# A change to a kernel

A Trainium2 kernel in raw Bass. Each change is traced through the code before it is run; then its result is given, and at the end why.

## The inputs

From the reference program:

~~~python
D_MODEL = 1024
BATCH = 1
SEQ = 512
DEPTH = 2
CHUNK = 64
Q_BLOCK = 128
EPS = 1e-6
D_PLE = 256
D_FF = 2816
A_HEADS = 8
A_KV_HEADS = 2
A_HEAD_DIM = 64
A_WINDOW = 128
A_WINDOW_CHUNKS = A_WINDOW // CHUNK
S5_CH = 256
S5_GROUP = 16
S5_GROUPS = S5_CH // S5_GROUP
S5_STATE = 64
C_HEADS = 8
C_HEAD_DIM = 64
C_Q_RANK = 256
C_KV_RANK = 128
IDX_HEADS = 4
IDX_DIM = 64
TOPK_MAX = 256
D_HEADS = 4
D_HEAD_DIM = 64
EV_WIDTHS = (A_HEADS * A_HEAD_DIM, A_KV_HEADS * A_HEAD_DIM, A_KV_HEADS * A_HEAD_DIM, S5_CH)
EV_IN = A_HEADS * A_HEAD_DIM + 2 * A_KV_HEADS * A_HEAD_DIM + S5_CH
EV_OUT = A_HEADS * A_HEAD_DIM + S5_CH
OD_WIDTHS = (C_Q_RANK, C_KV_RANK, IDX_DIM, IDX_HEADS,
             2 * D_HEADS * D_HEAD_DIM, 2 * D_HEADS * D_HEAD_DIM, 2 * D_HEADS * D_HEAD_DIM)
OD_IN = C_Q_RANK + C_KV_RANK + IDX_DIM + IDX_HEADS + 6 * D_HEADS * D_HEAD_DIM
OD_OUT = C_HEADS * C_HEAD_DIM + 2 * D_HEADS * D_HEAD_DIM
kernel_name = 'hybrid_streaming_encoder'
~~~

The reference program's inputs, by name, type and shape:

~~~text
x: float32 [1, 512, 1024]
p: float32 [2, 1, 512, 256]
norms: float32 [2, 4, 1024]
ffn_w_gate: float32 [2, 2, 1024, 2816]
ffn_w_up: float32 [2, 2, 1024, 2816]
ffn_w_down: float32 [2, 2, 2816, 1024]
ple_w_gate: float32 [2, 1024, 1024]
ple_w_proj: float32 [2, 256, 1024]
ev_w_in: float32 [1, 1024, 1024]
ev_w_out: float32 [1, 768, 1024]
a_sinks: float32 [1, 8]
s5_lam_re: float32 [1, 16, 64]
s5_lam_im: float32 [1, 16, 64]
s5_log_dt: float32 [1, 16]
s5_b_re: float32 [1, 16, 64, 16]
s5_b_im: float32 [1, 16, 64, 16]
s5_c_re: float32 [1, 16, 16, 64]
s5_c_im: float32 [1, 16, 16, 64]
s5_d: float32 [1, 16, 16]
s5_w_glu: float32 [1, 256, 256]
od_w_in: float32 [1, 1024, 1988]
od_w_out: float32 [1, 1024, 1024]
c_q_norm: float32 [1, 256]
c_kv_norm: float32 [1, 128]
c_w_uq: float32 [1, 256, 512]
c_w_uk: float32 [1, 128, 8, 64]
c_w_uv: float32 [1, 128, 8, 64]
c_w_qidx: float32 [1, 256, 256]
d_lam_q1: float32 [1, 64]
d_lam_k1: float32 [1, 64]
d_lam_q2: float32 [1, 64]
d_lam_k2: float32 [1, 64]
d_head_norm: float32 [1, 128]
final_norm: float32 [1024]
~~~

## The kernel

This version passes the check below. Parts that the changes do not touch are left out, as marked.

~~~python
from contextlib import ExitStack
import math
import concourse.bass as bass
from concourse import mybir
F32 = mybir.dt.float32
F32R = mybir.dt.float32r
I32 = mybir.dt.int32
ACT = mybir.ActivationFunctionType
ALU = mybir.AluOpType
AX_X = mybir.AxisListType.X
MULT, ADD, SUB = ALU.mult, ALU.add, ALU.subtract
P = 128
D = 1024
T = 512
FF = 2816
KD = D // P
NF = FF // P
BLOCKS = 8
SLOTS = 4
AHEAD = 2
EPS = 1e-6
GROUP = 4
QB = 128
NQ = T // QB
CH = 64
HD = 64
# ... lines 27 to 29 left out
LOWEST = -3e38
# ... lines 31 to 39 left out
FFN_UP, FFN_DOWN = 2 * NF, NF
EV_IN, EV_OUT, OD_IN, OD_OUT = 8, 6, 16, 8
PLE_ORDER = ("P0", "G0", "G1", "G2", "G3", "G4", "P1", "G5", "G6", "G7")
# ... lines 43 to 49 left out
IDX = 4
CHOOSING = tuple(m for m in range(NQ) if (m + 1) * QB > KEEP)
ROUNDS = KEEP // 8
UNITS = tuple([("d", m, i) for m in range(NQ) for i in range(4)]
              + [("c", m, i) for m in range(NQ) for i in range(HEADS)])
# ... lines 55 to 61 stand in the diff
             + [("q", i, i) for i in range(4)] + [("k", i, i) for i in range(4)]
             + [("v", i, 4 + i) for i in range(4)])
def encoder(nc, A, out):
    with ExitStack() as ctx:
# ... lines 66 to 70 left out
        h, _ = sb("h", [P, KD, T])
        x_hi, at_x = sb("x_hi", [P, KD, T], F32R)
        x_lo, at_x_lo = sb("x_lo", [P, KD, T], F32R)
        act_hi, at_hi = sb("act_hi", [P, NF * T], F32R)
        act_lo, at_lo = sb("act_lo", [P, NF * T], F32R)
# ... lines 76 to 84 left out
        ident, _ = sb("ident", [P, P])
        ones, _ = sb("ones", [P, P])
        minus, _ = sb("minus", [P, 1])
        gains, _ = sb("gains", [P, NORMS, KD])
        eps, _ = sb("eps", [P, 1])
        s5_par, _ = sb("s5_par", [P, 3, S5_J])
        sc, _ = sb("sc", [P, 40, S5_J])
        stat, _ = sb("stat", [P, 8, 16])
# ... lines 93 to 169 left out
        sq_d = over("sq_d", [P, 4, T], free_hi)
# ... lines 171 to 176 left out
        ps = ctx.enter_context(nc.psum_tensor("ps", [P, 8, T], F32))
# ... lines 178 to 183 left out
        h_loaded = [sem(f"h_loaded{i}") for i in range(KD // 2)]
# ... lines 185 to 188 left out
        h_ready = sem("h_ready")
# ... lines 190 to 223 left out
        ev = {n: sem(f"ev_{n}") for n in ("v_turned", "v_ready", "scores", "max", "bias", "exp",
                                          "sink_exp", "den", "recip", "normed", "turned",
                                          "turned_copied", "pv", "hi", "lo")}
        od_s = {n: sem(f"od_{n}") for n in (
# ... lines 228 to 234 stand in the diff
        def turn_of(first, j, i=0):
            return i + (first + j) // SLOTS
        def split_hi(act, first, j, i=0):
            if isinstance(i, int) and first + 4 * i + j >= CHUNKS:
                return
            slot = slot_of(first, j)
            act.wait_ge(raw_loaded[slot], turn_of(first, j, i) * 16 + 16)
            if not isinstance(i, int) or first + 4 * i + j >= SLOTS:
                act.wait_ge(chunk_used, i * 4 + (first + j - SLOTS + 1))
            act.activation(w_hi[:, slot], raw[:, slot], ACT.Copy).then_inc(hi_ready, 1)
        def split_lo(dve, first, j, i=0):
            if isinstance(i, int) and first + 4 * i + j >= CHUNKS:
                return
            slot = slot_of(first, j)
            dve.wait_ge(hi_ready, i * 4 + (first + j + 1))
            dve.tensor_tensor(w_lo[:, slot], raw[:, slot], w_hi[:, slot].bitcast(F32), SUB)\
               .then_inc(split_ready, 1)
        def z_base(n):
# ... lines 253 to 258 stand in the diff
            if n == 0:
                dve.wait_ge(h_loaded[k // 2], 16)
# ... lines 261 to 263 left out
        def reciprocal_root(dve, n):
            dve.wait_ge(std_ready, n + 1)
            dve.reciprocal(rstd[:], std[:]).then_inc(rstd_ready, 1)
# ... lines 267 to 273 stand in the diff
            def up(i, b):
                dve.wait_ge(chunk_used, i * 4 + (first + 2 * b + 2))
# ... lines 276 to 280 left out
            def low(i, b):
                dve.wait_ge(s["act_hi_ready"], i * 2 + (b + 1))
# ... lines 283 to 291 stand in the diff
                split_lo(dve, first, AHEAD + 3, i)
                gate(i, 1)
# ... lines 294 to 299 stand in the diff
                if d < GROUP - 1:
                    dve.wait_ge(tile_done, 3 * (2 * q + group) + d + 1)
                else:
                    dve.wait_ge(chunk_used, first + steps * (group + 1))
                dve.scalar_tensor_tensor(out=h[:, k], in0=ps[:, (4, 0)[group] + d], scalar=scale,
                                         in1=h[:, k], op0=MULT, op1=ADD).then_inc(h_ready, 1)
# ... lines 306 to 309 left out
            if loops > 1:
                with dve.Fori(0, loops, 1) as i:
                    for j in range(4):
                        split_lo(dve, first, AHEAD + j, i)
            else:
                loops = 0
            for j in range(4 * loops, steps):
                split_lo(dve, first, AHEAD + j)
            for j in range(steps):
                split_lo(dve, first, AHEAD + steps + j)
                if j < GROUP:
                    update(j)
                    if j:
# ... lines 323 to 339 stand in the diff
                   .then_inc(ple_term, 1)
# ... lines 341 to 349 stand in the diff
                    dve.tensor_tensor(t1[:, k % 2], ps[:, k % GROUP], rstd[:], MULT)\
                       .then_inc(ple_scaled, 1)
                    finish(k)
            if n + 1 < NORMS - 1:
                for k in range(KD):
                    gained_lo(dve, n + 1, k)
        def scale_tile(dve, n, first, j, bank, dsts):
            dve.wait_ge(chunk_used, first + j + 1)
            for dst, rows in dsts:
# ... lines 359 to 369 stand in the diff
                    s5_decay_dve(dve)
# ... lines 371 to 387 left out
        def cmul(do, temps, o_re, o_im, a_re, a_im, b_re_, b_im_, shape, sign=1):
# ... lines 389 to 399 left out
            if sign < 0:
                do(a, a, b, ADD)
                do(o_im, a, minus[:, 0:1].unsqueeze(2).to_broadcast(shape), MULT)
# ... lines 403 to 509 left out
        def ev_dve(dve):
# ... lines 511 to 515 left out
            def biggest(m):
# ... lines 517 to 524 left out
                dve.tensor_tensor(stat[:, 6 + m % 2, 0:HEADS], stat[:, m % 2, 0:HEADS], sc[:, SINKS],
                                  ADD).then_inc(ev["bias"], 1)
# ... lines 527 to 569 left out
            for m in range(NQ):
                if m + 2 < NQ:
# ... lines 572 to 585 left out
            for t in range(S5_T):
                dve.wait_ge(s5["hi_ready"], t + 1)
                span = slice((4 + t) * T, (5 + t) * T)
# ... lines 589 to 598 stand in the diff
                    dsts = [(ckv[:], whole)]
                elif j == 3:
# ... lines 601 to 605 left out
                if j == 8:
                    dve.wait_ge(od_s["std"], 2)
                    for i in range(2):
                        dve.reciprocal(sm[3 + i][:], sm[3 + i][:]).then_inc(od_s["rstd"], 1)
# ... lines 610 to 614 left out
        def od_dve(dve):
# ... lines 616 to 628 left out
            for b, m in enumerate(CHOOSING):
                keys = (m + 1) * QB
# ... lines 631 to 670 left out
            def mask(u):
                kind, m, hh = UNITS[u]
                keys = (m + 1) * QB
                for s in JOBS_OF[u]:
# ... lines 675 to 679 left out
                    dve.tensor_tensor_reduce(
                        out=sm[s % len(sm)][:, 0:keys], in0=ps[:, s % 3, 0:keys], in1=added,
                        scale=1.0, scalar=LOWEST, op0=ADD, op1=ALU.max,
                        accum_out=job[:, 0, s:s + 1]).then_inc(od_s["masked"], 1)
                for s in JOBS_OF[u]:
                    dve.wait_ge(od_s["masked"], s + 1)
                    dve.tensor_scalar(job[:, 1, s:s + 1], job[:, 0, s:s + 1], -SCALE, None, MULT)\
                       .then_inc(od_s["bias"], 1)
            def recip(u):
                for s in JOBS_OF[u]:
                    dve.wait_ge(od_s["exp"], s + 1)
                    dve.reciprocal(job[:, 3, s:s + 1], job[:, 2, s:s + 1]).then_inc(od_s["recip"], 1)
            def combine(u):
                if UNITS[u][0] != "d":
                    return
                keys = (UNITS[u][1] + 1) * QB
# ... lines 696 to 702 left out
            def out_lo(m):
                dve.wait_ge(od_s["c_hi"], m + 1)
                span = [a[:, 0:4 * T].rearrange("p (i t) -> p i t", i=4)[:, :, m * QB:(m + 1) * QB]
# ... lines 706 to 714 left out
            for u in range(len(UNITS)):
# ... lines 716 to 721 left out
                if u + 1 < len(UNITS):
                    combine(u + 1)
# ... lines 724 to 741 stand in the diff
                       .then_inc(od_s["d_lo"], 1)
            out_lo(NQ - 1)
        @block.vector
        def _(dve):
# ... lines 746 to 748 left out
            split_lo(dve, 0, 0)
            for k in range(KD):
                if k == 4:
                    split_lo(dve, 0, 1)
                gained_lo(dve, 0, k)
            ffn_up_dve(dve, 0, 0, STARTS[0])
            down_dve(dve, 1, STARTS[0] + FFN_UP, NF // 2, 0, 0.5,
# ... lines 756 to 760 left out
            down_dve(dve, 3, STARTS[3] + FFN_UP, NF // 2, 2, 0.5, lambda v: embedding_lo(v, 0))
            ple_dve(dve, 0, 3, STARTS[4])
            ffn_up_dve(dve, 2, 4, STARTS[5])
            down_dve(dve, 5, STARTS[5] + FFN_UP, NF // 2, 3, 0.5)
# ... lines 765 to 767 left out
            down_dve(dve, 7, STARTS[8] + FFN_UP, NF // 2, 5, 0.5, lambda v: embedding_lo(v, 1))
            ple_dve(dve, 1, 7, STARTS[9])
            reciprocal_root(dve, 8)
            for k in range(KD):
# ... lines 772 to 774 left out
        def _(sp):
# ... lines 776 to 799 left out
            sp.wait_ge(stored, 16 * KD // 2)
        def sum_squares(pool, n):
            done = SUM_STEPS * n
            for k in range(KD):
                if n == 0:
                    pool.wait_ge(h_loaded[k // 2], 16)
                else:
                    pool.wait_ge(h_ready, tiles_before(n, k))
# ... lines 808 to 835 left out
        def ev_pool(pool):
# ... lines 837 to 848 left out
            for m in range(NQ):
                pool.wait_ge(ev["recip"], m + 1)
                pool.tensor_tensor(prob[:, m % 2], prob[:, m % 2],
                                   stat[:, 4 + m % 2, 0:HEADS].unsqueeze(2)
                                   .to_broadcast([P, HEADS, P]), MULT).then_inc(ev["normed"], 1)
        def load_embedding(pool, layer, segment):
            pool.wait_ge(chunk_used, STARTS[segment + 1] - NF // 2 + 3)
            pool.dma_start(p_raw[:], A["pT"][layer].rearrange("(k p) t -> p k t", p=P))\
                .then_inc(p_loaded, 16)
        def od_pool(pool):
# ... lines 859 to 872 left out
            for u, (kind, m, hh) in enumerate(UNITS):
                s = JOBS_OF[u][0]
                keys = (m + 1) * QB
# ... lines 876 to 878 left out
                if u - NORM_AT in range(4):
                    i = u - NORM_AT
# ... lines 881 to 886 stand in the diff
            pool.memset(ones[:], 1.0).then_inc(const_ready, 1)
            pool.memset(minus[:], -1.0).then_inc(const_ready, 1)
            pool.memset(ident[:], 0.0).then_inc(const_ready, 1)
            pool.wait_ge(const_ready, 4)
            pool.affine_select(out=ident[:], in_=ident[:], compare_op=ALU.not_equal, fill=1.0,
# ... lines 892 to 908 left out
        def root(act, n):
            act.wait_ge(ssq_ready, n + 1)
            act.activation(std[:], ps[:, 3 if n in (3, 7) else 4], ACT.Sqrt, bias=eps[:, 0:1],
                           scale=1.0 / D).then_inc(std_ready, 1)
        def gained_hi(act, n, k):
            if n == 0:
                act.wait_ge(h_loaded[k // 2], 16)
            else:
                act.wait_ge(h_ready, tiles_before(n, k))
            act.activation(x_hi[:, k], h[:, k], ACT.Copy, scale=gains[:, n, k:k + 1])\
# ... lines 919 to 925 stand in the diff
            def product_hi(tile, b):
# ... lines 927 to 942 stand in the diff
            loops = steps // 4
            if loops > 1:
                with act.Fori(0, loops, 1) as i:
                    for j in range(4):
                        split_hi(act, first, AHEAD + j, i)
            else:
                loops = 0
            for j in range(4 * loops, steps):
                split_hi(act, first, AHEAD + j)
            for j in range(steps):
# ... lines 953 to 972 stand in the diff
                act.wait_ge(chunk_used, first + len(PLE_ORDER))
                for k in range(KD):
                    gained_hi(act, n + 1, k)
        def s5_turned_act(act):
            for half in range(4):
                act.wait_ge(tab_pe, half + 1)
                dst = (w_re, w_im)[half // 2]
                act.activation(dst[:, 4 * (half % 2):4 * (half % 2) + 4],
                               ps[:, 4 + half].rearrange("p (j q) -> p j q", j=4), ACT.Copy)\
                   .then_inc(tab_act, 1)
        def s5_taps_act(act):
            act.wait_ge(tab_pe, 5)
            act.activation(taps[:], ps[0:S5_P, 4:8].rearrange("p b (g x) -> p (b g) x", g=4),
                           ACT.Copy).then_inc(tab_taps, 1)
# ... lines 987 to 989 left out
            for s in range(S5_L):
# ... lines 991 to 999 stand in the diff
                                   u_ch[:, j - 2].rearrange("p (c s) -> p s c", s=S5_L), ACT.Copy)\
# ... lines 1001 to 1011 left out
        def ev_act(act):
            def exps(m):
                act.wait_ge(ev["bias"], m + 1)
                if m >= 2:
                    act.wait_ge(ev["turned"], m - 1)
                for hh in range(HEADS):
                    act.activation(prob[:, m % 2, hh],
                                   ps[:, 2 * (m % 2) + hh // 4, (hh % 4) * P:(hh % 4 + 1) * P],
                                   ACT.Exp, bias=stat[:, m % 2, hh:hh + 1], scale=SCALE,
                                   accum_out=stat[:, 2 + m % 2, hh:hh + 1]).then_inc(ev["exp"], 1)
                act.activation(stat[:, 6 + m % 2, 0:HEADS], stat[:, 6 + m % 2, 0:HEADS], ACT.Exp)\
                   .then_inc(ev["sink_exp"], 1)
            def turned(m):
# ... lines 1025 to 1027 left out
                act.activation(prob_t[:, m % 2], ps[:, 4:6].rearrange("p b (h q) -> p (b h) q", h=4),
                               ACT.Copy).then_inc(ev["turned_copied"], 1)
# ... lines 1030 to 1069 left out
            for t in range(S5_T):
                act.wait_ge(s5["prod_done"], t + 1)
                act.activation(act_hi[:, (4 + t) * T:(5 + t) * T], glu[:, t], ACT.Copy)\
                   .then_inc(s5["hi_ready"], 1)
        def block_out(act, kind, m):
# ... lines 1075 to 1077 left out
            if kind == "d":
                act.activation(od[:, :, m * QB:(m + 1) * QB], src, ACT.Copy)\
                   .then_inc(od_s["d_copied"], 1)
            else:
                act.activation(act_hi[:, 0:4 * T].rearrange("p (i t) -> p i t", i=4)
# ... lines 1083 to 1091 stand in the diff
                        act.activation(sm[3 + i][:], ps[:, 5 + i], ACT.Sqrt, bias=eps[:, 0:1],
                                       scale=1.0 / width).then_inc(od_s["std"], 1)
            act.wait_ge(od_s["lam"], 2)
            act.activation(sc[:, LAM, 0:2], sc[:, LAM, 0:2], ACT.Exp).then_inc(od_s["lam"], 1)
            for number, (kind, i, bank) in enumerate(PREP):
                act.wait_ge(od_s["prep"], number + 1)
                if kind == "weight":
                    last = act.activation(stat[:, 6, 0:NQ * IDX], ps[:, bank, 0:NQ * IDX], ACT.Copy,
                                          scale=IDX ** -0.5)
                elif kind == "index":
                    keys = (i // IDX + 1) * QB
                    if i // IDX > CHOOSING[0]:
                        act.wait_ge(od_s["index_step"], i - (CHOOSING[0] + 1) * IDX + 1)
                    last = act.activation(sm[i % IDX][:, 0:keys], ps[:, bank, 0:keys], ACT.Relu,
                                          scale=HD ** -0.5)
                else:
                    dst = {"q_idx": q_idx, "q": q_t, "k": k_t, "v": v_h, "dv": v_d}[kind]
                    last = act.activation(dst[:, i], ps[:, bank], ACT.Copy)
                last.then_inc(od_s["prep_read"], 1)
            def exps(u):
                keys = (UNITS[u][1] + 1) * QB
                for s in JOBS_OF[u]:
                    act.wait_ge(od_s["bias"], s + 1)
                    buf = sm[s % len(sm)][:, 0:keys]
                    act.activation(buf, buf, ACT.Exp, bias=job[:, 1, s:s + 1], scale=SCALE,
                                   accum_out=job[:, 2, s:s + 1]).then_inc(od_s["exp"], 1)
            def turned(u):
                keys = (UNITS[u][1] + 1) * QB
# ... lines 1120 to 1122 left out
                act.activation(pt[:, u % 2, 0:keys], ps[:, 3 + u % 2, 0:keys], ACT.Copy)\
# ... lines 1124 to 1126 left out
            for u, (kind, m, hh) in enumerate(UNITS):
                if u + 2 < len(UNITS):
                    exps(u + 2)
# ... lines 1130 to 1146 stand in the diff
            block_out(act, "c", NQ - 1)
        @block.scalar
        def _(act):
# ... lines 1150 to 1153 left out
            split_hi(act, 0, 0)
            for k in range(KD):
                if k == 4:
                    split_hi(act, 0, 1)
                gained_hi(act, 0, k)
            ffn_up_act(act, 0, 0, STARTS[0])
            down_act(act, 1, STARTS[0] + FFN_UP, NF // 2)
# ... lines 1161 to 1164 left out
            down_act(act, 3, STARTS[3] + FFN_UP, NF // 2, lambda a: embedding_hi(a, 0))
            ple_act(act, 0, 3, STARTS[4])
            ffn_up_act(act, 2, 4, STARTS[5])
            down_act(act, 5, STARTS[5] + FFN_UP, NF // 2)
# ... lines 1169 to 1171 left out
            down_act(act, 7, STARTS[8] + FFN_UP, NF // 2, lambda a: embedding_hi(a, 1))
            ple_act(act, 1, 7, STARTS[9])
            root(act, 8)
        def in_chunk(pe, first, j, bank, i=0, n=None, rhs=(x_hi, x_lo)):
            slot = slot_of(first, j)
            pe.wait_ge(split_ready, i * 4 + (first + j + 1))
            if n:
                pe.wait_ge(h_ready, tiles_before(n, GROUP))
            for k in range(KD):
                if n is not None:
                    pe.wait_ge(x_lo_ready, KD * n + k + 1)
                for part, (w, x) in enumerate(((w_hi, rhs[0]), (w_hi, rhs[1]), (w_lo, rhs[0]))):
                    last = pe.matmul(ps[:, bank], w[:, slot, k], x[:, k],
                                     start=(k == 0 and part == 0), stop=(k == KD - 1 and part == 2))
            last.then_inc(chunk_used, 1)
        def down_chunk(pe, first, j, group, start, stop_, rhs_hi, rhs_lo, i=0, whole=True):
            slot = slot_of(first, j)
            pe.wait_ge(split_ready, i * 4 + (first + j + 1))
            for d in range(GROUP):
                for row in range(2):
                    b = row * GROUP + d
# ... lines 1193 to 1196 left out
                if stop_ and d < GROUP - 1 and whole:
                    last.then_inc(tile_done, 1)
            last.then_inc(chunk_used, 1)
        def squares(pe, n):
            pe.wait_ge(sum_step, SUM_STEPS * (n + 1))
            pe.matmul(ps[:, 3 if n in (3, 7) else 4], ones[:], sumsq[:], start=True, stop=True)\
              .then_inc(ssq_ready, 1)
        def ffn_up_pe(pe, f, n, first):
# ... lines 1205 to 1211 stand in the diff
                    tile = i * 2 + j // 2
                    pe.wait_ge(s["up_scaled"] if j % 2 else s["gate_scaled"], tile - 1)
                    in_chunk(pe, first, j, j, i)
        def down_pe(pe, first, steps, ready):
            for group in range(2):
# ... lines 1217 to 1228 left out
                if steps > 8:
                    with pe.Fori(0, 2, 1) as i:
# ... lines 1231 to 1240 left out
        def ffn_pe(pe, f, n, first):
# ... lines 1242 to 1245 left out
            down_pe(pe, first + FFN_UP, NF // 2, ready)
        def ple_pe(pe, layer, n, first):
            for j, what in enumerate(PLE_ORDER):
                k = int(what[1])
# ... lines 1250 to 1256 stand in the diff
                    pe.wait_ge(split_ready, first + j + 1)
                    for d in range(GROUP):
                        for row in range(2):
                            b = row * GROUP + d
# ... lines 1261 to 1266 left out
                if k == 3:
                    pe.wait_ge(std_ready, n + 1)
# ... lines 1269 to 1282 stand in the diff
        def s5_turn_pe(pe, tile):
            if tile != EV_IN - 2:
# ... lines 1285 to 1287 left out
            for part, ab in enumerate((ab_re, ab_im)):
                for j in range(S5_J):
                    last = pe.transpose(ps[:, 4 + 2 * part + j // 4, (j % 4) * P:(j % 4 + 1) * P],
                                        ab[:, j].rearrange("p q s -> p (q s)"), ident[:])
# ... lines 1292 to 1384 left out
        def gates_pe(pe):
            pe.wait_ge(tab_in, 80)
            pe.wait_ge(s5["gelu_done"], 1)
            pe.wait_ge(ev["exp"], HEADS * NQ)
# ... lines 1389 to 1393 left out
        def od_norms_pe(pe, j):
            if j == 6:
                pe.wait_ge(od_s["sq_step"], 4)
                pe.matmul(ps[:, 5], ones[:], sm[0][:], start=True, stop=True).then_inc(od_s["ssq"], 1)
                pe.matmul(ps[:, 6], ones[:], sm[2][:], start=True, stop=True).then_inc(od_s["ssq"], 1)
        def od_pe(pe):
# ... lines 1400 to 1449 left out
            def turn(u):
# ... lines 1451 to 1458 left out
                for kb in range(m + 1):
                    last = pe.transpose(ps[:, 3 + u % 2, kb * QB:(kb + 1) * QB],
                                        sm[s % len(sm)][:, kb * QB:(kb + 1) * QB], ident[:])
                last.then_inc(od_s["turned"], 1)
            def values(u):
                kind, m, hh = UNITS[u]
                pe.wait_ge(od_s["turned_copied"], u + 1)
                if hh == 0:
                    if kind == "d" and m >= 2:
                        pe.wait_ge(od_s["d_copied"], m - 1)
                    if kind == "c" and m < 2:
                        pe.wait_ge(od_s["d_copied"], NQ - 1 + m)
                    if kind == "c" and m >= 2:
                        pe.wait_ge(od_s["c_lo"], m - 1)
                for kb in range(m + 1):
                    if kind == "d":
                        dst = ps[:, 5 + m % 2, hh * QB:(hh + 1) * QB]
                        lhs = v_d[:, kb, hh * P:(hh + 1) * P]
                    else:
                        rows = slice(HD * (hh % 2), HD * (hh % 2) + HD)
                        dst = ps[rows, 5 + m % 2, (hh // 2) * QB:(hh // 2 + 1) * QB]
                        lhs = v_h[:, kb, hh * HD:(hh + 1) * HD]
                    last = pe.matmul(dst, lhs, pt[:, u % 2, kb * QB:(kb + 1) * QB],
# ... lines 1482 to 1486 left out
            for u in range(len(UNITS)):
# ... lines 1488 to 1491 left out
                    values(u - 1)
# ... lines 1493 to 1502 stand in the diff
            pe.wait_ge(const_ready, 5)
# ... lines 1504 to 1506 left out
            def ev_ready(pe, m):
                if m == 0:
                    pe.wait_ge(ev["lo"], NQ)
# ... lines 1510 to 1519 left out
            def od_ready(pe, m):
                if m == 0:
                    pe.wait_ge(od_s["c_lo"], NQ)
                if m == 2:
                    pe.wait_ge(od_s["d_lo"], 4)
# ... lines 1525 to 1527 left out
            pe.wait_ge(h_ready, tiles_before(8, KD - 1))
# ... lines 1529 to 1532 left out
def _row_pairs(np, w):
    k, m = w.shape
    a = w.reshape(k // (2 * P), 2, P, m // (GROUP * P), GROUP, P).transpose(3, 0, 2, 1, 4, 5)
# ... lines 1536 to 1602 left out
~~~

## The check

Each version is built for the chip and then run in the instruction-level simulator with its race detector on. The run must end, and the outputs must be finite and agree with the reference within bounds. A version can fail by a data race, a semaphore race, a deadlock, NaN or inf, wrong values, a read of memory that it has not written, or a refusal by the build. The simulator fills memory that was never written with NaN and refuses most reads of bytes that still belong to an earlier tile. The race detector takes semaphore waits and drains, with what follows from them, as order. Queue order serves between TensorE's matmuls and transposes, except in the row-tile case below; on another engine it does not order a compute instruction's write after an earlier compute instruction's read, whatever the distance. It also counts as data races, when nothing orders them, two engines on one PSUM bank and 32-partition quadrant, reads included; two matmuls from different row tiles of one tiling mode into one bank and quadrant; and two Pool instructions in which different Q7 cores both read or both write the same 16 partitions, the cores being counted from each operand's start partition. A wait on an engine's compute instruction covers its earlier compute instructions. Most reads of SBUF or PSUM bytes last written under another tensor's name are refused, padding included.

## Change 1, to the kernel above

~~~diff
--- before.py
+++ after.py
@@ -55,7 +55,7 @@
 UNIT_OF = tuple(u for u, (kind, _, _) in enumerate(UNITS) for _ in range(2 if kind == "d" else 1))
 JOBS_OF = tuple(tuple(s for s, v in enumerate(UNIT_OF) if v == u) for u in range(len(UNITS)))
 FIRST_ROUNDS = 12
-NORM_AT = 33
+NORM_AT = 30
 PREP = tuple([("dv", i, 4 + i) for i in range(4)] + [("weight", 0, 0)]
              + [("q_idx", i, 1 + i) for i in range(2)]
              + [("index", m * IDX + i, 4 + i) for m in CHOOSING for i in range(IDX)]
@@ -228,7 +228,7 @@
             "w_loaded", "sq_step", "ssq", "std", "rstd", "latent", "prep", "prep_read", "lam",
             "index_step", "sel_step", "const", "scores", "masked", "bias", "exp",
             "recip", "scaled", "normed", "turned", "turned_copied", "pv", "c_hi", "c_lo", "d_copied",
-            "d_sq", "d_ssq", "d_mean", "d_std", "d_rstd", "d_out", "d_hi", "d_lo")}
+            "d_sq", "d_ssq", "d_std", "d_rstd", "d_diag", "d_spread", "d_out", "d_hi", "d_lo")}
         block = ctx.enter_context(nc.Block())
         def slot_of(first, j):
             return (first + j) % SLOTS
@@ -253,6 +253,7 @@
             return 0 if n == 1 else EV_IN
         def tiles_before(n, k):
             return KD * (n - 1) + k + 1
+        AFTER = 8
         SUM_STEPS = 2 * KD - 1
         def gained_lo(dve, n, k):
             dve.wait_ge(x_hi_ready, KD * n + k + 1)
@@ -267,7 +268,6 @@
             dve.wait_ge(rstd_ready, n + 1)
         def ffn_up_dve(dve, f, n, first):
             s = ffn_sems[f]
-            reciprocal_root(dve, n)
             def gate(i, b):
                 dve.wait_ge(chunk_used, i * 4 + (first + 2 * b + 1))
                 dve.tensor_tensor(t1[:, b], ps[:, 2 * b], rstd[:], MULT).then_inc(s["gate_scaled"], 1)
@@ -283,9 +283,11 @@
                 span = bass.ds((i * 2 + b) * T, T)
                 dve.tensor_tensor(act_lo[:, span], t2[:, b], act_hi[:, span].bitcast(F32), SUB)\
                    .then_inc(s["act_ready"], 1)
-            with dve.Fori(0, NF // 2, 1) as i:
+            def two_tiles(i, peeled=False):
                 split_lo(dve, first, AHEAD, i)
                 split_lo(dve, first, AHEAD + 1, i)
+                if peeled:
+                    reciprocal_root(dve, n)
                 gate(i, 0)
                 split_lo(dve, first, AHEAD + 2, i)
                 up(i, 0)
@@ -294,6 +296,9 @@
                 low(i, 0)
                 up(i, 1)
                 low(i, 1)
+            two_tiles(0, peeled=True)
+            with dve.Fori(1, NF // 2, 1) as i:
+                two_tiles(i)
         def down_dve(dve, n, first, steps, q, scale, after=None, beside=()):
             def update(k):
                 group, d = divmod(k, GROUP)
@@ -323,17 +328,16 @@
                         low(j - 1)
                 elif j - GROUP < len(beside):
                     beside[j - GROUP](dve)
+                if after and j == AFTER:
+                    after(dve)
             for k in range(min(steps, GROUP), KD):
                 update(k)
                 low(k - 1)
-            if after:
-                after(dve)
             low(KD - 1)
         def embedding_lo(dve, layer):
             dve.wait_ge(p_hi_ready, layer + 1)
             dve.tensor_tensor(p_lo[:], p_raw[:], p_hi[:].bitcast(F32), SUB).then_inc(p_ready, 1)
         def ple_dve(dve, layer, n, first):
-            reciprocal_root(dve, n)
             def finish(k):
                 dve.wait_ge(ple_gate, KD * layer + k + 1)
                 dve.tensor_tensor(t2[:, k % 2], ps[:, 4 + k % GROUP], t1[:, k % 2], MULT)\
@@ -341,9 +345,13 @@
                 dve.wait_ge(ple_term, KD * layer + k + 1)
                 dve.tensor_tensor(h[:, k], h[:, k], t2[:, k % 2], ADD).then_inc(h_ready, 1)
             for j, what in enumerate(PLE_ORDER):
-                split_lo(dve, first, AHEAD + j)
+                if what != "G1":
+                    split_lo(dve, first, AHEAD + j)
                 if what[0] == "G":
                     k = int(what[1])
+                    if k == 0:
+                        split_lo(dve, first, AHEAD + j + 1)
+                        reciprocal_root(dve, n)
                     dve.wait_ge(chunk_used, first + j + 1)
                     if k >= GROUP:
                         dve.wait_ge(chunk_used, first + PLE_ORDER.index("P1") + 1)
@@ -359,11 +367,14 @@
                 last = dve.tensor_tensor(dst, ps[rows, bank], rstd[rows], MULT)
             last.then_inc(z_ready, 1)
         def ev_in_dve(dve, n, first):
-            reciprocal_root(dve, n)
             everything = slice(0, P)
             dsts = [u_ch[:, 0], u_ch[:, 1], k_pad[:, CH:], v_pad[:, CH:]] + [zq[:, i] for i in range(4)]
             for j in range(EV_IN):
-                split_lo(dve, first, AHEAD + j)
+                if j != 1:
+                    split_lo(dve, first, AHEAD + j)
+                if j == 0:
+                    split_lo(dve, first, AHEAD + 1)
+                    reciprocal_root(dve, n)
                 scale_tile(dve, n, first, j, j % 4, [(dsts[j], everything)])
                 if j == 0:
                     s5_inputs_dve(dve)
@@ -589,10 +600,13 @@
                 dve.tensor_tensor(act_lo[:, span], glu[:, t], act_hi[:, span].bitcast(F32), SUB)\
                    .then_inc(s5["lo_ready"], 1)
         def od_in_dve(dve, n, first):
-            reciprocal_root(dve, n)
             half, whole = slice(0, HD), slice(0, P)
             for j in range(OD_IN):
-                split_lo(dve, first, AHEAD + j)
+                if j != 1:
+                    split_lo(dve, first, AHEAD + j)
+                if j == 0:
+                    split_lo(dve, first, AHEAD + 1)
+                    reciprocal_root(dve, n)
                 if j < 2:
                     dsts = [(cq[:, j], whole)]
                 elif j == 2:
@@ -724,18 +738,17 @@
                 kind, m, hh = UNITS[u]
                 if kind == "c" and hh == 0 and m:
                     out_lo(m - 1)
-                if u - NORM_AT - 7 in range(4):
-                    i = u - NORM_AT - 7
+                if u == NORM_AT + 6:
                     dve.wait_ge(od_s["d_std"], 1)
-                    dve.reciprocal(sq_d[:, i], sq_d[:, i]).then_inc(od_s["d_rstd"], 1)
+                    dve.reciprocal(stat[:, 5], stat[:, 4]).then_inc(od_s["d_rstd"], 1)
                 if u - NORM_AT - 8 in range(4):
                     i = u - NORM_AT - 8
-                    dve.wait_ge(od_s["d_rstd"], i + 1)
+                    dve.wait_ge(od_s["d_spread"], i + 1)
                     dve.scalar_tensor_tensor(out=od[:, i], in0=od[:, i], scalar=sc[:, LAM, 3:4],
-                                             in1=sq_d[:, i], op0=MULT, op1=MULT)\
+                                             in1=ps[:, 7], op0=MULT, op1=MULT)\
                        .then_inc(od_s["d_out"], 1)
-                if u - NORM_AT - 11 in range(4):
-                    i = u - NORM_AT - 11
+                if u - NORM_AT - 10 in range(4):
+                    i = u - NORM_AT - 10
                     dve.wait_ge(od_s["d_hi"], i + 1)
                     span = slice((4 + i) * T, (5 + i) * T)
                     dve.tensor_tensor(act_lo[:, span], od[:, i], act_hi[:, span].bitcast(F32), SUB)\
@@ -881,6 +894,14 @@
                     pool.wait_ge(od_s["d_copied"], NQ)
                     pool.tensor_tensor(sq_d[:, i], od[:, i], od[:, i], MULT)\
                         .then_inc(od_s["d_sq"], 1)
+                if u - NORM_AT - 7 in range(4):
+                    i = u - NORM_AT - 7
+                    pool.wait_ge(od_s["d_rstd"], 1)
+                    blocks = [P, NQ, QB]
+                    pool.tensor_tensor(sq_d[:, i].rearrange("p (m q) -> p m q", m=NQ),
+                                       ident[:].unsqueeze(1).to_broadcast(blocks),
+                                       stat[:, 5, NQ * i:NQ * i + NQ].unsqueeze(2)
+                                       .to_broadcast(blocks), MULT).then_inc(od_s["d_diag"], 1)
         @block.gpsimd
         def _(pool):
             pool.memset(eps[:], EPS).then_inc(const_ready, 1)
@@ -919,7 +940,6 @@
                .then_inc(x_hi_ready, 1)
         def ffn_up_act(act, f, n, first):
             s = ffn_sems[f]
-            root(act, n)
             def silu(tile, b):
                 act.wait_ge(s["gate_scaled"], tile + 1)
                 act.activation(t1[:, b], t1[:, b], ACT.Silu).then_inc(s["silu_done"], 1)
@@ -927,16 +947,18 @@
                 act.wait_ge(s["prod_done"], tile + 1)
                 act.activation(act_hi[:, bass.ds(tile * T, T)], t2[:, b], ACT.Copy)\
                    .then_inc(s["act_hi_ready"], 1)
-            def two_tiles(i):
+            def two_tiles(i, peeled=False):
                 split_hi(act, first, AHEAD, i)
                 split_hi(act, first, AHEAD + 1, i)
+                if peeled:
+                    root(act, n)
                 silu(i * 2, 0)
                 split_hi(act, first, AHEAD + 2, i)
                 product_hi(i * 2, 0)
                 split_hi(act, first, AHEAD + 3, i)
                 silu(i * 2 + 1, 1)
                 product_hi(i * 2 + 1, 1)
-            two_tiles(0)
+            two_tiles(0, peeled=True)
             with act.Fori(1, NF // 2, 1) as i:
                 two_tiles(i)
         def down_act(act, n, first, steps, after=None):
@@ -953,20 +975,23 @@
                 split_hi(act, first, AHEAD + steps + j)
                 if j < GROUP and n < NORMS - 1:
                     gained_hi(act, n, j)
+                if after and j == AFTER:
+                    after(act)
             if n < NORMS - 1:
                 for k in range(min(steps, GROUP), KD):
                     gained_hi(act, n, k)
-            if after:
-                after(act)
         def embedding_hi(act, layer):
             act.wait_ge(p_loaded, 16 * (layer + 1))
             act.activation(p_hi[:], p_raw[:], ACT.Copy).then_inc(p_hi_ready, 1)
         def ple_act(act, layer, n, first):
-            root(act, n)
             for j, what in enumerate(PLE_ORDER):
-                split_hi(act, first, AHEAD + j)
+                if what != "G1":
+                    split_hi(act, first, AHEAD + j)
                 if what[0] == "G":
                     k = int(what[1])
+                    if k == 0:
+                        split_hi(act, first, AHEAD + j + 1)
+                        root(act, n)
                     act.wait_ge(ple_scaled, KD * layer + k + 1)
                     act.activation(t1[:, k % 2], t1[:, k % 2], ACT.Sigmoid).then_inc(ple_gate, 1)
             if n + 1 < NORMS - 1:
@@ -991,9 +1016,12 @@
                 act.dma_start(flat[s::S5_L, :, s * S5_P:],
                               taps[:, :, 0:(S5_L - s) * S5_P]).then_inc(tab_moved, 16)
         def ev_in_act(act, n, first):
-            root(act, n)
             for j in range(EV_IN):
-                split_hi(act, first, AHEAD + j)
+                if j != 1:
+                    split_hi(act, first, AHEAD + j)
+                if j == 0:
+                    split_hi(act, first, AHEAD + 1)
+                    root(act, n)
                 if j in (2, 3):
                     act.wait_ge(z_ready, j - 1)
                     act.activation(u_sc[:, j - 2],
@@ -1083,9 +1111,12 @@
                                [:, :, m * QB:(m + 1) * QB], src, ACT.Copy).then_inc(od_s["c_hi"], 1)
         def od_act(act):
             first = STARTS[6]
-            root(act, 5)
             for j in range(OD_IN):
-                split_hi(act, first, AHEAD + j)
+                if j != 1:
+                    split_hi(act, first, AHEAD + j)
+                if j == 0:
+                    split_hi(act, first, AHEAD + 1)
+                    root(act, 5)
                 if j == 7:
                     act.wait_ge(od_s["ssq"], 2)
                     for i, width in enumerate((2 * P, P)):
@@ -1130,17 +1161,12 @@
                 turned(u)
                 if u and UNITS[u - 1][:2] != (kind, m):
                     block_out(act, *UNITS[u - 1][:2])
-                if u - NORM_AT - 2 in range(4):
-                    i = u - NORM_AT - 2
-                    act.wait_ge(od_s["d_ssq"], i + 1)
-                    act.activation(sq_d[:, i], ps[:, 7], ACT.Copy, scale=1.0 / P)\
-                       .then_inc(od_s["d_mean"], 1)
                 if u == NORM_AT + 6:
-                    act.wait_ge(od_s["d_mean"], 4)
-                    act.activation(sq_d[:], sq_d[:], ACT.Sqrt, bias=eps[:, 0:1])\
-                       .then_inc(od_s["d_std"], 1)
-                if u - NORM_AT - 10 in range(4):
-                    i = u - NORM_AT - 10
+                    act.wait_ge(od_s["d_ssq"], 4)
+                    act.activation(stat[:, 4], ps[:, 7, 0:16], ACT.Sqrt, bias=eps[:, 0:1],
+                                   scale=1.0 / P).then_inc(od_s["d_std"], 1)
+                if u - NORM_AT - 9 in range(4):
+                    i = u - NORM_AT - 9
                     act.wait_ge(od_s["d_out"], i + 1)
                     act.activation(act_hi[:, (4 + i) * T:(5 + i) * T], od[:, i], ACT.Copy)\
                        .then_inc(od_s["d_hi"], 1)
@@ -1205,7 +1231,7 @@
             s = ffn_sems[f]
             for j in range(4):
                 in_chunk(pe, first, j, j, n=n if j == 0 else None)
-                if j == 0:
+                if j == 1:
                     squares(pe, n)
             with pe.Fori(1, NF // 2, 1) as i:
                 for j in range(4):
@@ -1250,7 +1276,7 @@
                 if what[0] == "P":
                     if k == 0:
                         pe.wait_ge(p_ready, layer + 1)
-                        pe.wait_ge(h_ready, tiles_before(n, KD - 1))
+                        pe.wait_ge(h_ready, tiles_before(n, GROUP - 1))
                     else:
                         pe.wait_ge(ple_term, KD * layer + GROUP)
                     slot = slot_of(first, j)
@@ -1269,14 +1295,14 @@
                 if k >= GROUP:
                     pe.wait_ge(ple_scaled, KD * layer + k - GROUP + 1)
                 in_chunk(pe, first, j, k % GROUP, n=n if k == 0 else None)
-                if k == 0:
+                if k == 1:
                     squares(pe, n)
         def z_pe(pe, n, first, tiles, extra=None):
             for j in range(tiles):
                 if j >= 4:
                     pe.wait_ge(z_ready, z_base(n) + j - 3)
                 in_chunk(pe, first, j, j % 4, n=n if j == 0 else None)
-                if j == 0:
+                if j == 1:
                     squares(pe, n)
                 if extra:
                     extra(pe, j)
@@ -1493,10 +1519,18 @@
                 if u - NORM_AT - 2 in range(4):
                     i = u - NORM_AT - 2
                     pe.wait_ge(od_s["d_sq"], i + 1)
+                    for b in range(NQ):
+                        last = pe.matmul(ps[:, 7, NQ * i + b:NQ * i + b + 1],
+                                         sq_d[:, i, b * QB:(b + 1) * QB], ones[:, 0:1],
+                                         start=True, stop=True)
+                    last.then_inc(od_s["d_ssq"], 1)
+                if u - NORM_AT - 8 in range(4):
+                    i = u - NORM_AT - 8
+                    pe.wait_ge(od_s["d_diag"], i + 1)
                     if i:
-                        pe.wait_ge(od_s["d_mean"], i)
+                        pe.wait_ge(od_s["d_out"], i)
                     pe.matmul(ps[:, 7], ones[:], sq_d[:, i], start=True, stop=True)\
-                      .then_inc(od_s["d_ssq"], 1)
+                      .then_inc(od_s["d_spread"], 1)
             values(len(UNITS) - 1)
         @block.tensor
         def _(pe):
~~~

### Trace

1. The diff in order:
 - `NORM_AT` 33 to 30. `d_mean` removed, `d_diag` and `d_spread` added. `AFTER = 8`.
 - `ffn_up_dve` peels trip 0; the root moves behind two splits in ffn, ev_in and od_in and behind three in ple, on DVE and ACT.
 - `after` moves to j == 8 of the second down loop, on DVE and ACT.
 - The D norm becomes sums in ps[:, 7, 0:16], a root into `stat[:, 4]`, a reciprocal into `stat[:, 5]`, diagonals in `sq_d`, and a spread matmul into bank 7.
 - PE `squares` moves from chunk 0 to chunk 1; P0 waits for h tile GROUP-1.

2. Peeled ffn loop. Does a root wait on something behind itself? PE runs chunk 0, chunk 1, then `squares`. Chunk 1 needs `split_ready` first+2, and AHEAD = 2 puts splits first and first+1 in the preceding segment. Before the root come splits first+2 and first+3; ACT needs `chunk_used` first-1 and first for them, so neither needs this segment's chunks. Then `squares` waits for Pool's sums, ACT for `ssq_ready`, DVE for `std_ready`. PE next needs a gate only at i = 1. No cycle. The DVE loop now covers i = 0 as an int and 1 to 10 as a register; `gate` and `low` use plain arithmetic on i, and ACT was already peeled the same way.

3. ev_in and od_in. j = 0 issues splits 2 and 3, j = 1 issues none, j = 2 issues 4, so each split is issued once and in order. PE's first `z_ready` wait is at j = 4. Squares go to bank 4 while chunks use 0 to 3. Closed.

4. PLE. P0 is chunk first, G0 first+1, G1 first+2. Trip 0 issues split first+2, trip 1 issues first+3 and first+4; G1 skips its own, which is AHEAD+2 = 4, just issued. Split first+4 needs `chunk_used` first+1, which is P0. Does P0 wait on DVE behind this? It waits on `p_ready`, issued in the preceding down segment. Squares follow G1 into bank 3; G3 uses bank 3 only after `pe.wait_ge(std_ready, n + 1)`. Closed.

5. P0's weaker wait. P0's results go to banks 4 to 7, as `finish` reads `ps[:, 4 + k % GROUP]`. Their last readers are group 0 updates, `(4, 0)[group] + d`, k = 0..3. The wait for tiles_before(n, 3) covers exactly those. G0 to G3 write banks 0 to 3, read by updates 4 to 7: G0 waits for `x_lo_ready` of all eight tiles, and DVE issues `low(7)` after `update(7)`; `low` itself follows ACT's read of the updated tile. That orders all four banks.

6. Embedding moved earlier. steps = 11, so j = 8 is reached. Can it deadlock? DVE waits for `p_hi_ready`, ACT for `p_loaded`, Pool's load for `chunk_used` STARTS-11+3, that is first+14. Before j = 8's `after`, ACT issued split first+21, needing `chunk_used` first+18, so the load's own condition has been met. The remaining danger is Pool running `sum_squares` first, which would need h tiles 4 to 7 behind this wait; the call order is left out. A load waiting for mid-group chunks would have no use for that wait after the sums, so nothing printed shows a cycle.

7. Memory of `p_hi` and `p_lo`: their places are left out. If they lie over act tiles, `chunk_used` first+18 frees seven second-group chunks of two tiles each, tiles 0 to 13, while the load's count of three chunks suggests six tiles. No conflict appears.

8. D norm sums. `matmul(ps[:, 7, 4i+b], sq_d[:, i, b block], ones[:, 0:1])` gives out[q] = sum over p of sq_d[p, 128b+q], in 16 distinct columns. Each has start=True: does a later one destroy earlier columns? The Trainium skill's PSUM page says first_mm clears bits over the bank, not data, and nothing accumulates here. `ones` column is [128,1], legal. ACT waits for `d_ssq` 4 and reads 16 columns, all written, into `stat[:, 4]`, [P, 16], with scale 1/P and eps.

9. DVE waits `d_std` and writes `stat[:, 5]`. Pool waits `d_rstd`, then overwrites `sq_d[:, i]`: PE's reads of it are behind `d_ssq` 4, which precedes `d_std` and `d_rstd`. Diagonal block m holds rstd[q, 4i+m] at p = q; ones.T times it puts rstd of token 128m+q at that column on every partition. Values agree with the former broadcast. Pool touches SBUF only. The two broadcast views have shape [P, 4, 128]. Rows 4 and 5 of `stat` were used by the ev layer, far earlier; `od_act` also uses row 6, and other od uses are on left-out lines.

10. Bank 7. Spread 0 against ACT's read: `d_diag` follows `d_rstd`, which follows `d_std`. Spread i against DVE's read of spread i-1: `pe.wait_ge(od_s["d_out"], i)`. DVE reads after `d_spread`, with a single PSUM tensor input, legal. The write to `od` follows Pool's reads through `d_sq`. Closed.

11. Deadlock over units, 48 in all if HEADS is 8. Pool squares at 30..33, PE sums at 32..35, ACT root at 36, DVE reciprocal also at 36, Pool diagonals 37..40, PE spread 38..41, DVE product 38..41, ACT split 39..42, DVE low 40..43, below 48. DVE 36 waits for ACT of the same unit, after `turned`. Is that safe? DVE's `out_lo(m - 1)` at a block start waits for `block_out` in ACT's same unit, after `turned` and PE's values(u-1); the reciprocal sits in the same place after `combine`. DVE 38 waits for PE 38 behind values(37), the same depth. Pool 37 and PE 39 wait only for earlier units of DVE. No cycle on printed lines.

12. NORM_AT 30: `d_copied` reaches 4 at ACT unit 16, so the sources exist. What `sq_d` overlays is left out; only an overlay still live at units 30 to 32 would race, and no printed line shows one. ACT's act_hi tiles 4..7 follow `d_out`, which follows PE's read of `sq_d[:, i]`.

13. Forecast: the riskiest new access is the spread matmul overwriting bank 7, and `if i: pe.wait_ge(od_s["d_out"], i)` with the `d_diag` chain closes it. Residual risk lies in the left-out overlay of `sq_d` and Pool's call order. A pass is expected.

Verdict before the run: it passes the check (chance of passing: 77 in 100).

### Result

The version passed the check.

## Why change 1 passed

A near version deadlocked:

~~~text
DeadlockException: Deadlock detected!
simulate(): machine quiescent with 42 timeline(s) still parked — deadlock:
  core 0 I-10507: parked on SemWait { wait: SyncWait { sync_type: semaphore, id: 105, ant_name: Some("split_ready"), wait_mode: sem_ge_reg, wait_value: None, wait_reg: Some("SP_tmp_2571") }, receive_overhead_ns: 0 }
  core 0 I-1114: parked on SemWait { wait: SyncWait { sync_type: semaphore, id: 120, ant_name: Some("std_ready"), wait_mode: sem_ge_imm, wait_value: Some(4), wait_reg: None }, receive_overhead_ns: 7 }
[cut]
~~~

From that version to this one (the hunks that bear on the fault; 16 others are left out):

~~~diff
--- before.py
+++ after.py
@@ -335,5 +339,4 @@
             dve.tensor_tensor(p_lo[:], p_raw[:], p_hi[:].bitcast(F32), SUB).then_inc(p_ready, 1)
         def ple_dve(dve, layer, n, first):
-            reciprocal_root(dve, n)
             def finish(k):
                 dve.wait_ge(ple_gate, KD * layer + k + 1)
@@ -343,7 +346,11 @@
                 dve.tensor_tensor(h[:, k], h[:, k], t2[:, k % 2], ADD).then_inc(h_ready, 1)
             for j, what in enumerate(PLE_ORDER):
-                split_lo(dve, first, AHEAD + j)
+                if what != "G1":
+                    split_lo(dve, first, AHEAD + j)
                 if what[0] == "G":
                     k = int(what[1])
+                    if k == 0:
+                        split_lo(dve, first, AHEAD + j + 1)
+                        reciprocal_root(dve, n)
                     dve.wait_ge(chunk_used, first + j + 1)
                     if k >= GROUP:
@@ -964,9 +985,12 @@
             act.activation(p_hi[:], p_raw[:], ACT.Copy).then_inc(p_hi_ready, 1)
         def ple_act(act, layer, n, first):
-            root(act, n)
             for j, what in enumerate(PLE_ORDER):
-                split_hi(act, first, AHEAD + j)
+                if what != "G1":
+                    split_hi(act, first, AHEAD + j)
                 if what[0] == "G":
                     k = int(what[1])
+                    if k == 0:
+                        split_hi(act, first, AHEAD + j + 1)
+                        root(act, n)
                     act.wait_ge(ple_scaled, KD * layer + k + 1)
                     act.activation(t1[:, k % 2], t1[:, k % 2], ACT.Sigmoid).then_inc(ple_gate, 1)
~~~

The easiest place to break was PLE. `squares` now follows G1, which is chunk first+2 because `PLE_ORDER` starts "P0", "G0", "G1". `AHEAD` = 2 leaves only chunks first and first+1 split by the preceding segment.

In the near version `reciprocal_root(dve, n)` and `root(act, n)` still stood ahead of the loop. DVE therefore waited for `std_ready` before issuing split first+2. PE could not finish G1 without that split, so it could not run `squares`; `ssq_ready` and then `std_ready` never came.

The message fits: `std_ready` with wait_value 4 is n + 1 for n = 3, the call `ple_dve(dve, 0, 3, STARTS[4])`. The parked `split_ready` wait takes its value from `SP_tmp_2571`, so it is likely the weight loader, stuck as a consequence.

Here the root sits under `if k == 0:`, after P0's trip has issued split first+2 and after `split_lo(dve, first, AHEAD + j + 1)`. In ffn, ev_in and od_in `squares` follows chunk first+1, already split, so the old root position was harmless there. The rule comes from the code: every split that PE needs before `squares` must precede the root on DVE and ACT.

On a chip. No chip run of this version is shown, and a pass in the simulator leaves that open.

The trace in hindsight. The forecast was right. Step 4 decided it: trip 0 issues split first+2, and squares follow G1. It lists the right splits and the `chunk_used` need of split first+4, but does not say outright that split first+2 must precede the root. Step 5's conclusion holds, but its reason fails for bank 0: `in_chunk` waits for `x_lo_ready` tile by tile, so G0's first matmul into bank 0 follows only tile 0's. What orders bank 0 after update 4 is `pe.wait_ge(h_ready, tiles_before(n, GROUP))`; the eight-tile wait covers banks 1 to 3. Recounted and correct: the load's condition first+14, split first+21 needing first+18, and units 30 to 43 of 48.

Steps 6, 7 and 12 rested on left-out lines: Pool's call order, the places of `p_hi` and `p_lo`, and the overlay of `sq_d`. The pass settles these doubts for the checker. Step 9 also left other `stat` uses to unseen lines.

To carry over. When a statistic's matmul moves behind a later chunk, count for each segment which operand splits PE needs before it, and check that DVE and ACT issue them ahead of their wait for that statistic. A segment whose order puts another chunk first, as P0 does here, needs one split more.
